# A change to a kernel

A Trainium2 kernel in raw Bass. Each change is traced through the code before it is run; then its result is given, and at the end why.

## The inputs

From the reference program:

~~~python
D_MODEL = 1024
BATCH = 1
SEQ = 256
DEPTH = 2
HEAD_DIM = 64
N_SB = 6
N_DSA = 6
N_IDX = 8
IDX_DIM = 64
TOPK_MAX = 256
N_HG = 4
HG_DK = 128
HG_DV = 64
D_FF = 4 * D_MODEL
ROPE_THETA = 500000.0
ROT_DIM = HEAD_DIM // 4
Q_BLOCK = 128
HG_CHUNK = 64
EPS = 1e-6
F_MIN = 1e-12
NEG = -1e30
W_SB = N_SB * HEAD_DIM
W_DSA = N_DSA * HEAD_DIM
W_HF = N_HG * HG_DK
W_HV = N_HG * HG_DV
IDX_SCALE = (IDX_DIM * N_IDX) ** -0.5
SPLITS = (W_SB, W_SB, W_SB,
          W_DSA, HEAD_DIM, HEAD_DIM,
          N_IDX * IDX_DIM, IDX_DIM, N_IDX,
          W_HF, W_HF, W_HV, W_HV,
          D_MODEL, D_MODEL, D_MODEL)
D_IN = sum(SPLITS)
DEPTH_2 = 1
MEM_LEN = 256
GRID_W = 64
NA_HEADS = D_MODEL // (2 * HEAD_DIM)
NA_WIN_ROWS = 8
NA_WIN_COLS = 16
DIL_PAIRS = ((128, 1), (512, 4), (2048, 16))
DIL_GROUPS = len(DIL_PAIRS)
DIL_HEADS_PER_GROUP = D_MODEL // (4 * HEAD_DIM)
DIL_HEADS = DIL_GROUPS * DIL_HEADS_PER_GROUP
DIL_BLOCK = 128
MEM_HEADS = 4
T5_BUCKETS = 32
T5_MAX_DIST = 1024
def setup_inputs(seed=0):
    out = dict(first_inputs(seed))
    for name, value in second_inputs(seed + 1).items():
        if name != "x":
            out[name + "_2"] = value
    return out
def setup_inputs(seed=0):
    import zlib
    import numpy as np
    out = dict(_drawn_inputs(seed))
    spreads = {}
    factors = {'norm_mix': 3.234,
     'qn_dsa': 5.829,
     'kn_dsa': 6.961,
     'hgrn_lb': 3.562,
     'hgrn_onorm': 4.469,
     'g_mix_2': 8.0,
     'qk_gain_2': 4.251,
     't5_table_2': 4.041,
     'g_mem_2': 8.0,
     'b_r1_2': 64.0,
     'b_r2_2': 34.768,
     'na_rpb_2': 4.558,
     'g_ffn_2': 8.0}
    for name, (base, spread) in spreads.items():
        noise = np.random.default_rng([zlib.crc32(name.encode()), seed]).standard_normal(out[name].shape)
        drawn = base * np.exp(spread * noise) if base else spread * noise
        out[name] = jnp.asarray(drawn.astype(out[name].dtype))
    for name, factor in factors.items():
        out[name] = (out[name] * factor).astype(out[name].dtype)
    return out
~~~

## The kernel

This version passes the check below. Parts that the changes do not touch are left out, as marked.

~~~python
import math
from contextlib import ExitStack
import numpy as np
import concourse.bass as bass
from concourse import mybir
F32 = mybir.dt.float32
U32 = mybir.dt.uint32
ALU = mybir.AluOpType
ACT = mybir.ActivationFunctionType
AX = mybir.AxisListType
P = 128
T = 256
NT = T // P
D = 1024
KD = D // P
DEPTH = 2
HD = 64
# ... lines 18 to 20 left out
N_SB, N_DSA, N_IDX, N_HG, HG_DV, HG_CHUNK = 6, 6, 8, 4, 64, 64
# ... lines 22 to 24 left out
COL = {}
# ... lines 26 to 33 left out
D_FF = 4 * D
NF = D_FF // P
NA_HEADS, DIL_HPG, DIL_G, MEM_HEADS = 8, 4, 3, 4
IN2 = 4096
GRID = 64
N_EXP, N_GRP, EPG = 32, 4, 8
D_EXP = 512
DIL = ((128, 1), (512, 4), (2048, 16))
SLOTS = 4
CAP = 32
# ... lines 44 to 58 stand in the diff
FM = {n: (n, w - 1) for n, _, w in PROJ[-4:]}
def projections(l):
    return [p for p in PROJ if l == 0 or p[0] != "kv"]
# ... lines 62 to 74 left out
def attn_steps(n):
    s = []
    for u in range(n + 3):
        for kind, v in (("dl", u), ("dn", u - 1), ("dt", u - 2), ("dp", u - 3)):
# ... lines 79 to 84 stand in the diff
DOWN_THERE = (("m7", "m2"), ("m3", "m6"))
UP_ORDER = ("m1", "m5", "m4", "m2", "m6", "m3", "m7")
UP_PLACE = {"m2": ("ux", 0), "m6": ("ux", 1), "m3": ("ux", 2), "m7": ("ux", 3),
# ... lines 88 to 90 left out
def mixer_steps():
# ... lines 92 to 96 left out
    half = N_IDX // 2
# ... lines 98 to 116 left out
MIX = mixer_steps()
BESIDE_HEADS = [s[1] for s in MIX[MIX.index(("z", 0)):MIX.index(("u", 2))] if s[0] == "g"]
class Banks:
# ... lines 120 to 133 stand in the diff
        assert key not in self.at, key
        self.at[key] = (b, self.uses[b], self.fulls[b] if told else None)
        self.uses[b] += 1
        self.fulls[b] += told
    def bank(self, key):
        return self.at[key][0]
    def full(self, key):
        b, _, f = self.at[key]
        return self.full_sem[b], f + 1
    def freed(self, key):
        b, u, _ = self.at[key]
        return self.free_sem[b], u + 1
    def before(self, key):
        b, u, _ = self.at[key]
        return self.free_sem[b], u
def build(nc, a, out):
    ctx = ExitStack()
    with ctx:
        ctx.enter_context(nc.allow_non_contiguous_dma(reason="parameter columns of a few KiB"))
        def sb(name, shape, dt=F32):
            return ctx.enter_context(nc.sbuf_tensor(name, shape, dt))
        def sem(name):
            return ctx.enter_context(nc.semaphore(name))
        CW = a["c_main"].shape[1]
        FIRST = P + DEPTH * KD
        ring = sb("ring", [P, SLOTS, KD, 512])
        x = sb("x", [P, NT, D])
        own_slot = sb("own_slot", [P, KD, 512])
        hT = sb("hT", [P, KD, T])
        small = sb("small", [P, 512])
        REGION = 27584
        region = sb("region", [P, REGION + CW])
        cst = region[:, REGION:REGION + CW]
        class Cutter:
            def __init__(self, tile, end, at=0):
                self.tile, self.end, self.at = tile, end, at
            def cut(self, *dims):
                n = math.prod(dims)
                v = self.tile[:, self.at:self.at + n]
                self.at += n
                assert self.at <= self.end, self.at
                if len(dims) == 2:
                    v = v.rearrange("p (a b) -> p a b", a=dims[0])
                elif len(dims) == 3:
                    v = v.rearrange("p (a b c) -> p a b c", a=dims[0], b=dims[1])
                return v
        CST = Cutter(region, REGION + CW, REGION)
# ... lines 181 to 183 left out
        negtri, negones = c_(P), c_(P)
# ... lines 185 to 190 left out
        at_live = CST.at
        F0 = at_live - REGION
        ident = c_(P)
# ... lines 194 to 196 left out
        qkg = c_(6)
# ... lines 198 to 204 left out
        ss, sd, rs = s_(7, NT), s_(7, NT), s_(7, NT)
# ... lines 206 to 218 left out
        A = Cutter(region, REGION)
        sqT, skT, sv = A.cut(3, T), A.cut(3, T), A.cut(NT, 384)
# ... lines 221 to 240 left out
        osT, odT, ohT = A.cut(3, T), A.cut(3, T), A.cut(2, T)
        prb = [Cutter(region, REGION, at_sbA + 512 * j).cut(512) for j in range(3)]
        prT = [A.cut(512) for _ in range(2)]
# ... lines 244 to 250 left out
        mem_kv = Cutter(region, REGION, at_f + 3072).cut(NT, 512)
# ... lines 252 to 264 left out
        h_sums = M.cut(4, 4, P)
        M.at = REGION - 4096
        a_sums = [M.cut(5, 2, P) for _ in range(2)]
# ... lines 268 to 284 stand in the diff
        def oT2(c):
# ... lines 286 to 292 stand in the diff
        xg, yslot = X.cut(KD, P), X.cut(D)
        quad_hid, aTq = X.cut(512), X.cut(4, P)
        gateT = yslot[:, 512:768]
        wslot = [ring[:, j, :, :] for j in range(SLOTS)]
        at_put = X.at
        rl = X.cut(NT, 36)
        grp = [X.cut(NT, N_GRP) for _ in range(6)]
        fine = {n: X.cut(NT, N_EXP) for n in (1, 3, 4, 0, 2, 5)}
# ... lines 301 to 314 stand in the diff
        sgm = [S.cut(T) for _ in range(2)]
        hm = [S.cut(T) for _ in range(4)]
        zeros = S.cut(P)
        overflow = sb("overflow", [1, 8], mybir.dt.int32)
        psum = [ctx.enter_context(nc.psum_tensor(f"bank{b}", [P, 512], F32)) for b in range(8)]
        NA_ROW = NA_HEADS * 15 * 31
        kv_dram = nc.dram_tensor("mem_kv_rows", [P, NT * 512], F32, kind="Internal").ap()
        na_dram = nc.dram_tensor("na_bias_rows", [GRID, NA_ROW], F32, kind="Internal").ap()
        t5_row_dram = nc.dram_tensor("t5_rows", [12, 512], F32, kind="Internal").ap()
        t5_dram = nc.dram_tensor("t5_bias_rows", [12, P, 512], F32, kind="Internal").ap()
        gate_dram = nc.dram_tensor("gate_rows", [N_EXP, T], F32, kind="Internal").ap()
        bank_full = [sem(f"bank{b}_full") for b in range(8)]
        bank_free = [sem(f"bank{b}_free") for b in range(8)]
        slot_full = [sem(f"slot{j}_full") for j in range(MSLOTS)]
# ... lines 329 to 348 left out
        chunk_at = {c[0]: n for n, c in enumerate(chunks)}
# ... lines 350 to 358 left out
        def slot(n):
            return ring[:, n % SLOTS, :, :]
        bk = Banks(bank_full, bank_free)
        last_use = [None] * NCH
        def used(chunk, key):
            last_use[chunk_at[chunk]] = bk.full(key)
        def give_turns(l, name, half):
            for j in (2 * half, 2 * half + 1):
                bk.give((l, name, j))
        for l in range(DEPTH):
# ... lines 369 to 383 left out
            for s in MIX:
# ... lines 385 to 388 left out
                elif s[0] == "g":
                    bk.give((l,) + s, long=s[1] in BESIDE_HEADS)
                    if s[1] % 4 == 3:
                        used((l, ("g", s[1] // 4)), (l,) + s)
# ... lines 393 to 401 stand in the diff
                elif s[0] == "dt":
                    bk.give((l, "dt", s[1], 0))
                elif s[0] == "dp" and s[1] % 2 == 0:
# ... lines 405 to 434 left out
        class Attention:
            def __init__(self, tag, first, duos, prb, prT, pair_out):
                self.tag, self.first, self.duos = tag, first, duos
                self.prb, self.prT, self.pair_out = prb, prT, pair_out
            def parts(self, u):
                return [(0, 2), (2, 3)] if len(self.duos[u][0]) == 3 else [(0, 1)]
            def in_parts(self, u):
                return sum(len(d[0]) > 1 for d in self.duos[:u + 1])
        def heads_of(bufs, col):
            return [[b[:, col + HD * hh:col + HD * hh + HD] for b in bufs] for hh in range(2)]
        dsa, dpl = [], N_DSA // 2 * NT
        for l in range(DEPTH):
            duos = []
            for u in range(dpl):
# ... lines 449 to 455 stand in the diff
        for pair in PAIR_ORDER:
# ... lines 457 to 502 stand in the diff
        give_turns(2, "h2T", 1)
        bk.give((2, "rank"))
        bk.give_at((2, "gateT"), 7)
# ... lines 506 to 508 left out
        for q in range(QUADS):
# ... lines 510 to 526 left out
            for c in range(3):
                n_used += 1
                exp_last.append((expert_chunk_used, n_used))
# ... lines 530 to 537 stand in the diff
            [[[bk.freed((l, w, n, i) if w == "wo" else (l, w, DOWN_THERE[n][i])) for i in range(NT)] for n in range(2)]
             for l, w in ((0, "wo"), (0, "down"), (1, "wo"), (1, "down"), (2, "wo"))]
        mem_there = [[(mem_loaded, 16)] * NT] * 2
# ... lines 541 to 548 left out
        N_MIX, N_MEM, N_MLP, N_P, N_FFN = (0, 3), 1, (2, 4), 5, 6
# ... lines 550 to 563 left out
        def load_chunk(queue, m):
# ... lines 565 to 575 left out
            if c < 8:
                r0 = 256 * (c % 4)
                src = a["w1_2" if c < 4 else "w3_2"][0, es, r0:r0 + 256, :].rearrange("e (p k) n -> p e (k n)", p=P)
            else:
                r0 = P * (c - 8)
                src = a["w2_2"][0, es, r0:r0 + P, :].rearrange("e p n -> p e n")
            if j != HALVES:
                queue.dma_start(dst, src).then_inc(exp_arrive[m][0], 16)
            else:
                for h in range(2):
                    queue.dma_start(two_halves[h], src[:, 2 * h:2 * h + 2, :]).then_inc(exp_arrive[m][0], 16)
        def load_expert(queue, q, ex):
            src = a[("w1_2", "w3_2", "w2_2")[q % 3]][0, bass.ds(ex, 1), :, :].rearrange("e (k p) n -> p (e k) n", p=P)
            dst = wslot[q]
            if q % 3 == 2:
                dst = dst.rearrange("p k n -> p (k n)").rearrange("p (k n) -> p k n", k=4)
            queue.dma_start(dst, src).then_inc(slot_full[q], 16)
        def load_expert_chunks(queue):
# ... lines 594 to 601 stand in the diff
                elif EXP_SLOT[m] < SLOTS:
                    queue.wait_ge(*last_use[NCH - SLOTS + (EXP_SLOT[m] - NCH) % SLOTS])
                else:
                    queue.wait_ge(*bk.freed((2, "pair", KD - 1)))
# ... lines 606 to 608 left out
        def _(sp):
            sp.dma_start(cst[:, F0:F0 + FIRST], a["c_main"][:, F0:F0 + FIRST]).then_inc(first_loaded, 16)
            rows = a["x"].rearrange("b (i p) d -> p (b i) d", p=P)
            first = a["w_in"][0, :, COL["dq"]:COL["dq"] + 512].rearrange("(k p) n -> p k n", p=P)
            sp.dma_start(x[:, :, 0:512], rows[:, :, 0:512]).then_inc(x_loaded, 16)
            sp.dma_start(slot(0)[:, 0:4, :], first[:, 0:4, :]).then_inc(first_half_loaded, 16)
            sp.dma_start(x[:, :, 512:1024], rows[:, :, 512:1024]).then_inc(x_late_loaded, 16)
            sp.dma_start(slot(0)[:, 4:8, :], first[:, 4:8, :]).then_inc(arrive[0][0], 16)
            for n, (_, l, name, r0, kt, c0, w) in enumerate(chunks):
# ... lines 618 to 623 left out
                if n >= SLOTS:
                    sp.wait_ge(*last_use[n - SLOTS])
                s = slot(n)
                if name == "w_br":
                    k = 0
                    for part, kk in (("w_br_sb", 3), ("w_br_dsa", 3), ("w_br_hgrn", 2)):
                        src = a[part][l, :, c0:c0 + w].rearrange("(k p) n -> p k n", p=P)
                        sp.dma_start(s[:, k:k + kk, 0:w], src).then_inc(arrive[n][0], 16)
# ... lines 632 to 696 left out
        def _(pe):
            mm, turn = nc.tensor.matmul, nc.tensor.transpose
            def bank_of(key):
                if bk.at[key][1]:
                    pe.wait_ge(*bk.before(key))
                return psum[bk.bank(key)]
            def full(ins, key):
                ins.then_inc(bank_full[bk.bank(key)], 1)
            def arrived(chunk):
                n = chunk_at[chunk]
                pe.wait_ge(*arrive[n])
                return slot(n)
            def wait_freed(keys):
                last = {}
                for k in keys:
                    s, v = bk.freed(k)
                    last[bk.bank(k)] = max(v, last.get(bk.bank(k), 0))
                for b in sorted(last):
                    pe.wait_ge(bank_free[b], last[b])
            def turn_half(n, half):
                src, there, (l, name), _, _, _ = norms[n]
                for w in there[half]:
                    pe.wait_ge(*w)
                for j in (2 * half, 2 * half + 1):
                    b = bank_of((l, name, j))
                    for k in (2 * j, 2 * j + 1):
                        for i in range(NT):
                            c = T * (k % 2) + P * i
                            t = turn(b[:, c:c + P], src[:, i, k * P:(k + 1) * P], ident)
                    full(t, (l, name, j))
# ... lines 727 to 735 left out
            def token_major(key, w, act, i, halves=(0, 1)):
                b, cols = bank_of(key) if 0 in halves else psum[bk.bank(key)], w.shape[2]
                for k in range(4 * halves[0], 4 * halves[-1] + 4):
                    t = mm(b[:, 0:cols], act(k)[:, i * P:(i + 1) * P], w[:, k, :],
                           start=(k == 0), stop=(k == KD - 1))
                if 1 in halves:
                    full(t, key)
            def first_rows(n, keys, w, act):
                turned(n, 0)
                if n == 0:
                    pe.wait_ge(first_half_loaded, 16)
                token_major(keys[0], w, act, 0, (0,))
                turn_half(n, 1)
                token_major(keys[1], w, act, 1, (0,))
                turned(n, 1)
                if n == 0:
                    pe.wait_ge(*arrive[0])
                for i in range(NT):
                    token_major(keys[i], w, act, i, (1,))
            def h_tile(k):
# ... lines 756 to 758 left out
            def attention(at, kind, u):
                segs, i, _ = at.duos[u]
                U = at.first + u
                if kind == "dl":
                    for part, (g0, g1) in enumerate(at.parts(u)):
                        b = [bank_of((at.tag, "dl", u, part, hh)) for hh in range(2)]
                        for g in range(g0, g1):
                            q, kk, _ = segs[g]
                            for hh in range(2):
                                r = slice(HD * hh, HD * hh + HD)
                                t = mm(b[hh][:, T * (g - g0):T * (g - g0) + T], q[r, i * P:(i + 1) * P], kk[r, :],
                                       start=True, stop=True)
                                if g == g1 - 1:
# ... lines 772 to 778 stand in the diff
                            for kt in range(NT):
                                c = T * (len(segs) * hh + g) + P * kt
                                t = turn(b[:, T * hh + P * kt:T * hh + P * kt + P], p[:, c:c + P], ident)
                        full(t, (at.tag, "dt", u, g))
                elif kind == "dp":
                    key = (at.tag, "pair", u // 2)
                    b = bank_of(key) if u % 2 == 0 else psum[bk.bank(key)]
                    wait_freed([(at.tag, "dt", u, g) for g in range(len(segs))])
# ... lines 787 to 796 left out
            for l in range(DEPTH):
# ... lines 798 to 818 left out
                for s in MIX:
# ... lines 820 to 831 left out
                    elif kind in FM:
                        rows = [slice(HD * hh, HD * hh + HD) for hh in range(2)]
# ... lines 834 to 846 left out
                    elif kind == "z":
                        c = s[1]
# ... lines 849 to 870 stand in the diff
                        if c == 0:
                            wait_freed([(l, "sv", 0), (l, "sv", 1)])
# ... lines 873 to 989 left out
                for c4 in range(8):
# ... lines 991 to 998 left out
                    for m in PRODUCTS:
# ... lines 1000 to 1005 left out
                                   start=(c4 == 0 and t2 == 0), stop=(c4 == 7 and t2 == 1))
                        if c4 == 7:
# ... lines 1008 to 1045 stand in the diff
                    mm(psum[b][:, :], ident, oT2_rows, start=True, stop=True)
            oT2_rows = PP[:, 0, 0:512]
            token_major((2, "router", 0), wr, h_tile, 0, (0,))
# ... lines 1049 to 1197 left out
        def _(act):
# ... lines 1199 to 1204 left out
            def read(key):
                act.wait_ge(*bk.full(key))
                return psum[bk.bank(key)]
            def free(ins, key):
                ins.then_inc(bank_free[bk.bank(key)], 1)
            def norm(n):
# ... lines 1211 to 1224 left out
                else:
                    link(t)
                    A_(sd[:, n, :], ss[:, n, :], ACT.Sqrt, bias=eps_c, scale=1.0 / D).then_inc(ss_ready, 1)
            def seg_square(j):
                buf, col, nh, g, sc, c = segments[j]
                w = nh * HD
                for i in range(NT):
                    keys = [(0, "kv", i)] if j == 0 else \
                        [(2, "p", cc, i) for cc in range(col // 512, (col + w - 1) // 512 + 1)]
                    for k in keys:
                        act.wait_ge(*bk.freed(k))
                if j >= 1:
                    act.wait_ge(seg_sums, j)
                src = buf[:, :, col:col + w]
                dst = (squares if j else mem_squares)[:, 0:NT * w].rearrange("p (i f) -> p i f", i=NT)
                A_(dst, src, ACT.Square).then_inc(seg_squared, 1)
            def seg_sqrt(j):
                nh = segments[j][2]
                act.wait_ge(seg_sums, j + 1)
                A_(seg_sd[:, :, 0:nh], seg_ss[:, :, 0:nh], ACT.Sqrt, bias=eps_c, scale=1.0 / HD).then_inc(seg_std, 1)
            def attention(at, kind, u):
                segs, i, _ = at.duos[u]
                U, w = at.first + u, T * len(at.duos[u][0])
                if kind == "dl":
                    if len(at.parts(u)) > 1:
                        act.wait_ge(rowmax_ready, at.in_parts(u))
# ... lines 1251 to 1257 stand in the diff
                elif kind == "dt":
                    if U >= 2:
                        act.wait_ge(probsT_used, U - 1)
# ... lines 1261 to 1263 left out
                elif kind == "dp" and u % 2 == 1:
                    act.wait_ge(probsT_used, U + 1)
# ... lines 1266 to 1268 left out
            for l in range(DEPTH):
# ... lines 1270 to 1304 left out
                for s in MIX:
# ... lines 1306 to 1341 left out
                    elif kind == "u":
                        two = sbL[:, 2 * s[1]:2 * s[1] + 2, :]
                        for h in (2 * s[1], 2 * s[1] + 1):
                            act.wait_ge(*bk.freed((l, "u", h)))
# ... lines 1346 to 1361 left out
                    elif kind == "on":
                        act.wait_ge(o_sums, l + 1)
                        A_(sd8, ss8, ACT.Sqrt, bias=eps_c, scale=1.0 / HD).then_inc(o_std, 1)
# ... lines 1365 to 1370 left out
                for n in range(16):
                    c, t2 = n // 2, n % 2
                    A_(corners[t2][:, 6, :], read((l, "uy", c, t2))[:, 0:P], ACT.Copy).then_inc(m1_copied, 1)
                    act.wait_ge(*bk.freed((l, "uy", c, t2)))
                    four = corners[t2][:, 0:4, :]
                    link(A_(four, four, ACT.Relu))
# ... lines 1377 to 1400 stand in the diff
                A_(dst[:, 2 * j, :], b[:, 0:T], ACT.Copy, scale=gain[:, 2 * j:2 * j + 1])
                free(A_(dst[:, 2 * j + 1, :], b[:, T:2 * T], ACT.Copy, scale=gain[:, 2 * j + 1:2 * j + 2]), (2, "h2T", j))
            for half in range(2):
                for i in range(NT):
# ... lines 1405 to 1407 left out
                    act.wait_ge(*there[half][i])
# ... lines 1409 to 1413 left out
            A_(sd[:, N_FFN, :], ss[:, N_FFN, :], ACT.Sqrt, bias=eps_c, scale=1.0 / D).then_inc(ss_ready, 1)
            act.wait_ge(rs_ready, N_FFN + 1)
            act.wait_ge(*bk.full((2, "h2T", 3)))
            for i in range(NT):
                A_(x[:, i, :], x[:, i, :], ACT.Copy, scale=rs[:, N_FFN, i:i + 1]).then_inc(h_rows_ready, 1)
# ... lines 1419 to 1447 left out
        def _(dve):
# ... lines 1449 to 1454 left out
            def read(key):
                dve.wait_ge(*bk.full(key))
                return psum[bk.bank(key)]
            def free(ins, key):
                ins.then_inc(bank_free[bk.bank(key)], 1)
# ... lines 1460 to 1463 left out
            def norm(n):
# ... lines 1465 to 1476 left out
                if n in N_MIX:
# ... lines 1478 to 1481 left out
                    V.tensor_scalar(rs_idx[:, l, :], rs[:, n, :], IDX_SCALE, None, ALU.mult).then_inc(rs_ready, 1)
                else:
                    V.tensor_copy(sd[:, n, :], rs[:, n, :]).then_inc(rs_ready, 1)
# ... lines 1485 to 1492 left out
            def seg_sum(j):
                buf, col, nh, g, sc, c = segments[j]
                w = nh * HD
                dve.wait_ge(seg_squared, j + 1)
                src = (squares if j else mem_squares)[:, 0:NT * w].rearrange("p (i h d) -> p i h d", i=NT, h=nh)
                V.tensor_reduce(seg_ss[:, :, 0:nh], src, AX.X, ALU.add).then_inc(seg_sums, 1)
            def seg_norm(j):
                buf, col, nh, g, sc, c = segments[j]
                dve.wait_ge(seg_std, j + 1)
                link(V.reciprocal(seg_r[:, :, 0:nh], seg_sd[:, :, 0:nh]))
                if sc != 1.0:
                    link(V.tensor_scalar(seg_r[:, :, 0:nh], seg_r[:, :, 0:nh], sc, None, ALU.mult))
                v = buf[:, :, col:col + nh * HD].rearrange("p i (h d) -> p i h d", h=nh)
                for i in range(NT):
                    t = V.tensor_tensor(v[:, i], v[:, i], bc(seg_r[:, i, 0:nh].unsqueeze(2), [nh, HD]), ALU.mult)
# ... lines 1508 to 1514 stand in the diff
                        for g in range(len(at.duos[u - 3][0])):
                            dve.wait_ge(*bk.full((at.tag, "dt", u - 3, g)))
                    if U >= 3:
                        dve.wait_ge(exps_ready, U - 2)
                    if len(parts) == 1:
                        for hh in range(2):
                            key = (at.tag, "dl", u, 0, hh)
                            free(V.tensor_tensor_reduce(out=p[:, w * hh:w * hh + w], in0=read(key)[:, 0:T], in1=bias[hh][0],
                                                        scale=-1.0, scalar=3.0e38, op0=ALU.add, op1=ALU.min,
# ... lines 1524 to 1539 left out
                elif kind == "dn":
                    dve.wait_ge(exps_ready, U + 1)
# ... lines 1542 to 1617 left out
            for l in range(DEPTH):
# ... lines 1619 to 1809 left out
                        free(V.tensor_tensor(xs, read((l, "wo", n, i))[:, :], xs, ALU.add), (l, "wo", n, i))
# ... lines 1811 to 1813 left out
                V.tensor_scalar(neg_rs, rs[:, N_MLP[l], :], -1.0, None, ALU.mult).then_inc(neg_rs_ready, 1)
# ... lines 1815 to 1829 left out
                        t = V.scalar_tensor_tensor(out=xs, in0=b[:, :], scalar=by, in1=xs, op0=ALU.mult, op1=ALU.add)
                    free(t, (l, "down", m))
                    own((l, "down", m))
# ... lines 1833 to 1860 stand in the diff
                    free(V.tensor_tensor(xs, read((2, "wo", n, i))[:, :], xs, ALU.add), (2, "wo", n, i))
                    if n and not i:
                        _, _, _, gain, dst, _ = norms[N_FFN]
                        b = read((2, "h2T", 1))
                        V.tensor_scalar(dst[:, 2, :], b[:, 0:T], gain[:, 2:3], None, ALU.mult)
                        free(V.tensor_scalar(dst[:, 3, :], b[:, T:2 * T], gain[:, 3:4], None, ALU.mult), (2, "h2T", 1))
            _, _, _, gain, dst, _ = norms[N_FFN]
# ... lines 1868 to 1873 left out
            V.tensor_reduce(ss[:, N_FFN, :], ss_ffn, AX.X, ALU.add).then_inc(ffn_summed, 1)
            ffn_rows(3)
            dve.wait_ge(ss_ready, N_FFN + 1)
            V.reciprocal(rs[:, N_FFN, :], sd[:, N_FFN, :]).then_inc(rs_ready, 1)
            dve.wait_ge(rs_ready, N_FFN + 1)
# ... lines 1879 to 2023 left out
    cols.append(np.eye(P, dtype=f))
# ... lines 2025 to 2061 left out
~~~

## The check

Each version is built for the chip and then run in the instruction-level simulator with its race detector on. The run must end, and the outputs must be finite and agree with the reference within bounds. A version can fail by a data race, a semaphore race, a deadlock, NaN or inf, wrong values, a read of memory that it has not written, or a refusal by the build. The simulator fills memory that was never written with NaN and refuses most reads of bytes that still belong to an earlier tile.

## Change 1, to the kernel above

~~~diff
--- before.py
+++ after.py
@@ -44,15 +44,15 @@
 QUADS = N_EXP // 4
 QCH = 12
 MSLOTS = 12
-EXP_SLOT = (11, 3, 0, 9, 4, 5, 6, 7, 8, 1, 10, 2)
+EXP_SLOT = (8, 9, 11, 3, 0, 6, 7, 4, 5, 1, 10, 2)
 HALVES = 10
 OWN = 11
 DMA_SCRATCH = 2048
 RING = 6
-PAIR_ORDER = (0, 4, 1, 6, 2, 5, 3, 7)
-P_ORDER = (0, 1, 3, 4, 5, 7, 2, 6)
-PT_BEHIND = {5: range(0, 4), 6: range(4, 10), 7: range(10, 12)}
-PT_NEEDS = {5: 3, 6: 5, 7: 6}
+PAIR_ORDER = (4, 5, 0, 1, 2, 3, 6, 7)
+P_ORDER = (3, 4, 5, 7, 6, 0, 1, 2)
+PT_NEEDS = (5, 5, 6, 6, 2, 2, 2, 3, 3, 3, 4, 1)
+DIL_UNITS, NA_UNITS = 4, 12
 PT_GAIN = (0, 0, 1, 1, 2, 2, 2, 3, 3, 3, 4, 5)
 PROJ = (("d", 512, 2), ("iq", 512, 2), ("ik", 72, 2), ("kv", 512, 2), ("hi", 256, 2), ("hg", 256, 2), ("sv", 384, 2),
         ("hf", 512, 4), ("hq", 512, 4), ("sk", 384, 3), ("sq", 384, 3))
@@ -79,6 +79,34 @@
             if 0 <= v < n:
                 s.append((kind, v))
     return s
+def block2_steps():
+    def p(c, i):
+        return [("p", c, i, half) for half in range(2)]
+    def turns(*pairs):
+        return [("pt", c2) for c2 in pairs]
+    def unit(u):
+        return [st for st in (("dl", u), ("dn", u - 1), ("dt", u - 2), ("dp", u - 3))
+                if (st[1] >= NA_UNITS - 8) and st[1] < 16]
+    def w(n, i, *ks):
+        return [("w", n, i, k) for k in ks]
+    s = p(4, 0) + p(4, 1) + [("sg", 1)] + p(5, 0) + p(5, 1) + [("sg", 2)] + turns(4, 5, 6)
+    s += p(7, 0) + p(7, 1) + [("sg", 3)] + turns(7, 8, 9) + [("nb",), ("tb",)]
+    p6, p0, p1, p2 = [p(c, 0) + p(c, 1) for c in (6, 0, 1, 2)]
+    s += [p6[0], ("dl", 0), p6[1], ("dl", 1), ("dn", 0), p6[2], ("dl", 2), ("dn", 1), ("dt", 0)]
+    s += [p6[3], ("dl", 3), ("dn", 2), ("dt", 1), p0[0], ("dp", 0), ("dn", 3), ("dt", 2)]
+    s += [p0[1], ("dp", 1), ("dt", 3), p0[2], ("dp", 2), p0[3], ("dp", 3), ("sg", 4)]
+    s += p1[:3] + turns(0, 1) + p1[3:] + [("sg", 5)] + p2[:2] + turns(2, 3) + [p2[2], ("tb",)]
+    s += unit(4) + [p2[3]] + unit(5) + turns(10, 11)
+    fill = {6: w(0, 0, 4), 7: w(0, 1, 4), 8: w(0, 0, 5), 9: w(0, 1, 5)}
+    for k in range(4):
+        fill[10 + 2 * k], fill[11 + 2 * k] = w(0, 0, k), w(0, 1, k)
+    for u in range(6, 19):
+        four = unit(u)
+        s += four[:1] + fill.get(u, []) + four[1:]
+    s += w(0, 0, 6) + w(0, 1, 6) + w(1, 0, 4, 5, 0, 1) + w(0, 0, 7) + w(0, 1, 7) + w(1, 0, 2, 3, 6, 7)
+    return s + [("th",)] + w(1, 1, 4, 5, 0, 1, 2, 3, 6, 7)
+B2 = block2_steps()
+WO_FIRST, WO_LAST = 4, 7
 PRODUCTS = ("m1", "m4", "m5", "m2", "m7", "m3", "m6")
 ADDS = {"m1": ((0, 0, 1), (1, 1, 1)), "m4": ((0, 0, 1), (1, 0, 1)), "m5": ((0, 0, -1), (0, 1, 1)),
         "m2": ((1, 0, 1), (1, 1, -1)), "m7": ((0, 0, 1),), "m3": ((0, 1, 1), (1, 1, 1)), "m6": ((1, 1, 1),)}
@@ -120,14 +148,14 @@
     def __init__(self, full, free):
         self.full_sem, self.free_sem = full, free
         self.uses, self.fulls = [0] * 8, [0] * 8
-        self.turn, self.long_turn = 0, 0
+        self.turn, self.long_turn, self.ring = 0, 0, RING
         self.at = {}
     def give(self, key, long=False, told=True):
         if long:
             b = RING + self.long_turn % 2
             self.long_turn += 1
         else:
-            b = self.turn % RING
+            b = self.turn % self.ring
             self.turn += 1
         self.give_at(key, b, told)
     def give_at(self, key, b, told=True):
@@ -268,17 +296,29 @@
         C = Cutter(region, REGION)
         xn2, aux = C.cut(NT, D), C.cut(NT, D)
         PP, kv = C.cut(NT, IN2), C.cut(NT, 512)
-        PT = C.cut(24, T)
-        na_bias = C.cut(NA_HEADS, 6, GRID)
-        dil_bias = C.cut(12, 384)
+        zero_bias = C.cut(T)
+        def slot_at(j):
+            return at_live - 4096 * (HALVES - j)
+        assert C.at <= slot_at(6)
+        C6, C7 = Cutter(region, slot_at(7), slot_at(6)), Cutter(region, slot_at(8), slot_at(7))
+        PT = {c2: C6.cut(2, T) for c2 in (4, 5, 6, 7, 8, 9, 2, 3)}
+        na_bias = C7.cut(NA_HEADS, 6, GRID)
+        PT |= {c2: C7.cut(2, T) for c2 in (0, 1)}
+        PT |= {10 + j: PP[:, 1, 512 * j:512 * j + 512].rearrange("p (a t) -> p a t", a=2) for j in range(2)}
+        dil_bias = Cutter(region, REGION, slot_at(8)).cut(12, 384)
+        def PTt(c):
+            return PT[c // 2][:, c % 2, :]
+        own_flat = own_slot[:, :, :].rearrange("p k n -> p (k n)")
         xn2_flat = xn2.rearrange("p i d -> p (i d)")
         aux_flat = aux.rearrange("p i d -> p (i d)")
-        PT_flat = PT.rearrange("p c t -> p (c t)")
         hT_flat = hT[:, :, :].rearrange("p k t -> p (k t)")
-        prb2 = [hT_flat[:, 0:1536], xn2_flat[:, 0:1536], PP[:, 0, 1536:3072]]
         prT2 = [aux_flat[:, 0:1536], PP[:, 1, 1536:3072]]
-        zero_bias = aux_flat[:, 1536:1792]
-        squares = xn2_flat[:, 0:1536]
+        dil_out = aux_flat[:, 1536:2048]
+        squares = own_flat[:, 1536:3072]
+        def prb2(u):
+            if u % 3 == 0:
+                return (own_flat if u < DIL_UNITS else hT_flat)[:, 0:1536]
+            return xn2_flat[:, 0:1536] if u % 3 == 1 else PP[:, 0, 1536:3072]
         gT_flat = gT.rearrange("p m t -> p (m t)")
         t5_onehot, t5_tab = gT_flat[0:32, 2048:3584], gT_flat[0:32, 5120:5132]
         t5_rows = gT_flat[0:4, 3584:5120]
@@ -286,7 +326,7 @@
             if c < 4:
                 return PP[:, 0, T * c:T * c + T]
             if c < 6:
-                return hT_flat[:, 1536 + T * (c - 4):1536 + T * (c - 3)]
+                return dil_out[:, T * (c - 4):T * (c - 3)]
             return xn2_flat[:, 1536 + T * (c - 6):1536 + T * (c - 5)]
         X = Cutter(region, REGION)
         ffn_squares = X.cut(NT, D)
@@ -301,14 +341,13 @@
         put = Cutter(region, at_put + 72 + 48 + 192, at_put).cut(T)
         one = [X.cut(NT, 1) for _ in range(12)]
         pick = X.cut(NT, P)
-        at_six = X.at + 2 * 4096
-        wslot += [X.cut(KD, 512) for _ in range(5)]
-        wslot.append(Cutter(region, at_live, at_live - 4096).cut(KD, 512))
+        assert X.at <= slot_at(SLOTS)
+        at_six = slot_at(6)
+        wslot += [Cutter(region, at_live, slot_at(j)).cut(KD, 512) for j in range(SLOTS, HALVES)]
         x_out = Cutter(region, at_live, at_live - 4096).cut(NT, D)
         two_halves = [ffn_squares.rearrange("p i d -> p (i d)").rearrange("p (e f) -> p e f", e=2),
                       hT_flat.rearrange("p (e f) -> p e f", e=2)]
         wslot += [None, own_slot[:, :, :]]
-        assert X.at <= at_live - 4096
         S = Cutter(region, at_six + 4096 + P, at_six)
         aT = [S.cut(4, T) for _ in range(2)]
         gate = [S.cut(T) for _ in range(2)]
@@ -393,9 +432,12 @@
                 elif s[0] == "t5" and l == 0:
                     for g in range(DIL_G):
                         bk.give((2, "t5", g))
-                elif s[0] in ("z", "u"):
+                elif s[0] == "z":
                     for h in (2 * s[1], 2 * s[1] + 1):
-                        bk.give((l, s[0], h))
+                        bk.give((l, "z", h))
+                elif s[0] == "u":
+                    for h in (2 * s[1], 2 * s[1] + 1):
+                        bk.give_at((l, "u", h), bk.bank((l, "z", h)))
                 elif s[0] == "dl":
                     for hh in range(2):
                         bk.give((l, "dl", s[1], 0, hh))
@@ -449,7 +491,7 @@
                 pair, i = u // 2, u % 2
                 v = [[dv[:, kt, :] for kt in range(NT)]] * 2
                 duos.append(([(RT[:, pair, :], RT[:, 3, :], v)], i, [[negsel[:, i, :]]] * 2))
-            dsa.append(Attention(l, l * dpl, duos, prb, prT, lambda pair: odT[:, pair, :]))
+            dsa.append(Attention(l, l * dpl, duos, lambda u: prb[u % 3], prT, lambda pair: odT[:, pair, :]))
         PPi, kvi = [PP[:, kt, :] for kt in range(NT)], [kv[:, kt, :] for kt in range(NT)]
         dil_rows = dil_bias.rearrange("p (g h) c -> p g h c", g=DIL_G)
         duos2 = []
@@ -457,46 +499,51 @@
             for i in range(NT):
                 if pair < 4:
                     m0 = 2 - 2 * i
-                    segs = [(PT[:, pair, :], PT[:, 4 + pair, :], heads_of(PPi, 1024 + P * pair))]
+                    segs = [(PTt(pair), PTt(4 + pair), heads_of(PPi, 1024 + P * pair))]
                     bias = [[na_bias[:, 2 * pair + hh, m0:m0 + 4, :].rearrange("p m c -> p (m c)")] for hh in range(2)]
                 elif pair < 6:
                     c0 = P - P * i
-                    segs = [(PT[:, 8 + 2 * g + pair - 4, :], PT[:, 14 + 2 * g + pair - 4, :],
+                    segs = [(PTt(8 + 2 * g + pair - 4), PTt(14 + 2 * g + pair - 4),
                              heads_of(PPi, 3072 + 256 * g + P * (pair - 4))) for g in range(DIL_G)]
                     bias = [[dil_rows[:, 0:2, 2 * (pair - 4) + hh, c0:c0 + T], dil_rows[:, 2, 2 * (pair - 4) + hh, c0:c0 + T]]
                             for hh in range(2)]
                 else:
-                    segs = [(PT[:, 14 + pair, :], PT[:, 16 + pair, :], heads_of(kvi, 256 + P * (pair - 6)))]
+                    segs = [(PTt(14 + pair), PTt(16 + pair), heads_of(kvi, 256 + P * (pair - 6)))]
                     bias = [[zero_bias]] * 2
                 duos2.append((segs, i, bias))
         att2 = Attention(2, DEPTH * dpl, duos2, prb2, prT2, lambda n: oT2(PAIR_ORDER[n]))
-        ATT2_STEPS = attn_steps(len(duos2))
-        for n, c in enumerate(P_ORDER):
-            for i in range(NT):
-                bk.give((2, "p", c, i))
-                if n == 0 and i == 0:
-                    give_turns(2, "hT", 1)
-            used((2, ("p", c)), (2, "p", c, 1))
-            if n == 7:
-                for hh in range(2):
-                    bk.give((2, "dl", 0, 0, hh))
-            for c2 in PT_BEHIND.get(n, ()):
-                bk.give((2, "pt", c2))
-        for s in ATT2_STEPS[1:]:
-            if s[0] == "dl":
-                for part in range(len(att2.parts(s[1]))):
+        bk.give((2, "p", P_ORDER[0], 0))
+        give_turns(2, "hT", 1)
+        bk.give((2, "p", P_ORDER[0], 1))
+        used((2, ("p", P_ORDER[0])), (2, "p", P_ORDER[0], 1))
+        for st in B2:
+            if st[0] == "p" and st[3] == 0:
+                bk.give((2,) + st[:3])
+                if st[2] == 1:
+                    used((2, ("p", st[1])), (2,) + st[:3])
+            elif st[0] == "pt":
+                bk.give((2,) + st)
+            elif st[0] == "dl":
+                if st[1] == DIL_UNITS:
+                    bk.ring = 4
+                for part in range(len(att2.parts(st[1]))):
                     for hh in range(2):
-                        bk.give((2, "dl", s[1], part, hh))
-            elif s[0] == "dt":
-                for g in range(len(duos2[s[1]][0])):
-                    bk.give((2, "dt", s[1], g))
-            elif s[0] == "dp" and s[1] % 2 == 0:
-                bk.give((2, "pair", s[1] // 2), long=True, told=False)
+                        bk.give((2, "dl", st[1], part, hh))
+            elif st[0] == "dt":
+                for g in range(len(duos2[st[1]][0])):
+                    bk.give((2, "dt", st[1], g))
+            elif st[0] == "dp" and st[1] % 2 == 0:
+                bk.give((2, "pair", st[1] // 2), long=True, told=False)
+            elif st[0] == "w" and st[3] == WO_FIRST:
+                _, n, i, _ = st
+                if n == 0:
+                    bk.give_at((2, "wo", 0, i), 4 + i)
+                else:
+                    bk.give((2, "wo", 1, i))
+            elif st[0] == "th":
+                bk.ring = RING
+                give_turns(2, "h2T", 0)
         for n in range(2):
-            for i in range(NT):
-                if n and i:
-                    give_turns(2, "h2T", 0)
-                bk.give((2, "wo", n, i))
             used((2, ("wo", n)), (2, "wo", n, 1))
         for i in range(NT):
             bk.give((2, "router", i))
@@ -530,8 +577,8 @@
             exp_last.append(bk.full((2, "eo", q, 1)))
         ROUNDS = N_EXP // 2
         base2 = list(bk.uses)
-        segments = [(mem_kv, 0, 4, 5, 1.0, 0), (PP, 0, 8, 0, 0.125, 0), (PP, 512, 8, 1, 1.0, 1),
-                    (PP, 1536, 12, 2, 0.125, 4), (PP, 2304, 12, 3, 1.0, 5), (PP, 3840, 4, 4, 0.125, 7)]
+        segments = [(mem_kv, 0, 4, 5, 1.0, 0), (PP, 1536, 12, 2, 0.125, 4), (PP, 2304, 12, 3, 1.0, 5),
+                    (PP, 3840, 4, 4, 0.125, 7), (PP, 0, 8, 0, 0.125, 0), (PP, 512, 8, 1, 1.0, 1)]
         tiles2 = [(PP, 128 * c) for c in range(8)] + [(PP, 1536 + 128 * c) for c in range(12)] + \
                  [(PP, 3840), (PP, 3968), (kv, 0), (kv, 128)]
         x_there = [[[(x_loaded, 16)] * NT, [(x_late_loaded, 16)] * NT]] + \
@@ -594,8 +641,13 @@
             for m in range(QUADS * QCH):
                 if m >= MSLOTS:
                     queue.wait_ge(*exp_last[m - MSLOTS])
+                elif EXP_SLOT[m] in (8, 9):
+                    queue.wait_ge(*bk.freed((2, "dl", DIL_UNITS - 1, 1, 1)))
                 elif EXP_SLOT[m] == OWN:
-                    pass
+                    queue.wait_ge(*bk.full((2, "dt", DIL_UNITS - 1, DIL_G - 1)))
+                    queue.wait_ge(seg_sums, len(segments))
+                elif EXP_SLOT[m] in (6, 7):
+                    queue.wait_ge(*bk.freed((2, "dl", NA_UNITS - 1, 0, 1)))
                 elif EXP_SLOT[m] == HALVES:
                     queue.wait_ge(ffn_squared, 2 * NT)
                     queue.wait_ge(*bk.freed((2, "router", NT - 1)))
@@ -772,7 +824,7 @@
                                     full(t, (at.tag, "dl", u, part, hh))
                 elif kind == "dt":
                     pe.wait_ge(probs_ready, U + 1)
-                    p = at.prb[U % 3]
+                    p = at.prb(u)
                     for g in range(len(segs)):
                         b = bank_of((at.tag, "dt", u, g))
                         for hh in range(2):
@@ -849,22 +901,18 @@
                         wait_freed([(l, n, c) for n in ("sq", "sk")])
                         b = [bank_of((l, "z", 2 * c + hh)) for hh in range(2)]
                         for hh, r in enumerate(rows):
-                            mm(b[hh][:, 0:T], skT[r, c, 0:P], sqT[r, c, :], start=True, stop=True)
+                            mm(b[hh][:, 0:T], skT[r, c, 0:P], sqT[r, c, :], start=True, stop=False)
                         for hh, r in enumerate(rows):
-                            t = mm(b[hh][:, T:T + P], skT[r, c, P:T], sqT[r, c, P:T], start=True, stop=True)
+                            t = mm(b[hh][:, T:T + P], skT[r, c, P:T], sqT[r, c, P:T], start=False, stop=True)
                             full(t, (l, "z", 2 * c + hh))
                     elif kind == "u":
                         pe.wait_ge(sp_ready, l * 3 + s[1] + 1)
                         c = s[1]
                         b = [bank_of((l, "u", 2 * c + hh)) for hh in range(2)]
-                        for hh, r in enumerate(rows):
-                            mm(b[hh][:, 0:T], skT[r, c, 0:P], sqT[r, c, :], start=True, stop=False)
-                        for hh, r in enumerate(rows):
-                            mm(b[hh][:, T:T + P], skT[r, c, P:T], sqT[r, c, P:T], start=False, stop=False)
                         for hh in range(2):
                             L = sbL[:, 2 * c + hh, :]
-                            mm(b[hh][:, 0:384], negtri, L, start=False, stop=False)
-                            t = mm(b[hh][:, P:T], negones, L[:, T:T + P], start=False, stop=True)
+                            mm(b[hh][:, 0:384], negtri, L, start=False, stop=False, skip_group_check=True)
+                            t = mm(b[hh][:, P:T], negones, L[:, T:T + P], start=False, stop=True, skip_group_check=True)
                             full(t, (l, "u", 2 * c + hh))
                     elif kind == "o":
                         c = s[1]
@@ -1008,38 +1056,50 @@
                             full(t, key)
                     if c4 < 7:
                         t.then_inc(down_chunk_used, 1)
-            for n, c in enumerate(P_ORDER):
-                w, keys = arrived((2, ("p", c))), [(2, "p", c, i) for i in range(NT)]
-                if n == 0:
-                    first_rows(N_P, keys, w, h_tile)
-                else:
-                    for i in range(NT):
-                        token_major(keys[i], w, h_tile, i)
-                if n == 7:
-                    wait_freed([(2, "pt", c2) for c2 in (0, 2)])
-                    attention(att2, "dl", 0)
-                if n in PT_BEHIND:
-                    pe.wait_ge(seg_normed, PT_NEEDS[n])
-                    if n == 7:
+            first_rows(N_P, [(2, "p", P_ORDER[0], i) for i in range(NT)], arrived((2, ("p", P_ORDER[0]))), h_tile)
+            for st in B2:
+                kind = st[0]
+                if kind == "p":
+                    _, c, i, half = st
+                    w = arrived((2, ("p", c))) if i == 0 and half == 0 else slot(chunk_at[(2, ("p", c))])
+                    token_major((2, "p", c, i), w, h_tile, i, (half,))
+                elif kind == "pt":
+                    c2 = st[1]
+                    pe.wait_ge(seg_normed, PT_NEEDS[c2])
+                    if c2 == 11:
                         pe.wait_ge(kv_loaded, 16)
-                    for c2 in PT_BEHIND[n]:
-                        b = bank_of((2, "pt", c2))
-                        for j in range(2):
-                            buf, col = tiles2[2 * c2 + j]
-                            for i in range(NT):
-                                t = turn(b[:, T * j + i * P:T * j + (i + 1) * P], buf[:, i, col:col + P], ident)
-                        full(t, (2, "pt", c2))
-            wait_freed([(2, "pt", c2) for c2 in range(12)])
-            wait_freed([(2, "p", c, i) for c in range(8) for i in range(NT)])
-            for kind, u in ATT2_STEPS[1:]:
-                attention(att2, kind, u)
-            wait_freed([(2, "pair", pr) for pr in range(KD)])
-            for n in range(2):
-                w = arrived((2, ("wo", n)))
-                for i in range(NT):
-                    if n and i:
-                        turn_half(N_FFN, 0)
-                    token_major((2, "wo", n, i), w, oT2, i)
+                    b = bank_of((2, "pt", c2))
+                    for j in range(2):
+                        buf, col = tiles2[2 * c2 + j]
+                        for i in range(NT):
+                            t = turn(b[:, T * j + i * P:T * j + (i + 1) * P], buf[:, i, col:col + P], ident)
+                    full(t, (2, "pt", c2))
+                elif kind in ("dl", "dt", "dp"):
+                    if st == ("dl", 0):
+                        wait_freed([(2, "pt", c2) for c2 in range(4, 10)])
+                    elif st == ("dp", 0):
+                        wait_freed([(2, "p", c, i) for c in (7, 6) for i in range(NT)])
+                    elif st == ("dl", DIL_UNITS):
+                        wait_freed([(2, "pt", c2) for c2 in range(4)])
+                    elif st == ("dp", DIL_UNITS):
+                        wait_freed([(2, "p", 2, i) for i in range(NT)])
+                    elif st == ("dl", NA_UNITS):
+                        wait_freed([(2, "pt", c2) for c2 in (10, 11)])
+                    attention(att2, kind, st[1])
+                elif kind == "w":
+                    _, n, i, k = st
+                    key = (2, "wo", n, i)
+                    if k == WO_FIRST and i == 0:
+                        arrived((2, ("wo", n)))
+                    b = bank_of(key) if k == WO_FIRST else psum[bk.bank(key)]
+                    if n == 0 and i == 0:
+                        wait_freed([(2, "pair", PAIR_ORDER.index(k))])
+                    t = mm(b[:, :], oT2(k)[:, i * P:(i + 1) * P], slot(chunk_at[(2, ("wo", n))])[:, k, :],
+                           start=(k == WO_FIRST), stop=(k == WO_LAST))
+                    if k == WO_LAST:
+                        full(t, key)
+                elif kind == "th":
+                    turn_half(N_FFN, 0)
             turned(N_FFN, 0)
             def spin(b, n):
                 for _ in range(n):
@@ -1251,7 +1311,7 @@
                     for hh in range(2):
                         if len(at.parts(u)) == 1:
                             act.wait_ge(*bk.freed((at.tag, "dl", u, 0, hh)))
-                        p = at.prb[U % 3][:, w * hh:w * hh + w]
+                        p = at.prb(u)[:, w * hh:w * hh + w]
                         t = A_(p, p, ACT.Exp, bias=nmax[:, U % 3, hh:hh + 1], scale=1.0 if len(segs) > 1 else -1.0,
                                accum_out=esum[:, U % 3, hh:hh + 1])
                     t.then_inc(exps_ready, 1)
@@ -1377,24 +1437,25 @@
                     A_(tiles[:, c, t2], four.rearrange("p (f i) t -> p f (i t)", f=2), ACT.Square).then_inc(hid_ready, 1)
             norm(N_P)
             act.wait_ge(rs_ready, N_P + 1)
-            for n, c in enumerate(P_ORDER):
-                if n == 7:
+            def projected(c, i):
+                free(A_(PP[:, i, 512 * c:512 * c + 512], read((2, "p", c, i))[:, :], ACT.Copy, scale=rs[:, N_P, i:i + 1]),
+                     (2, "p", c, i))
+            for i in range(NT):
+                projected(P_ORDER[0], i)
+            for st in B2:
+                if st[0] == "p" and st[3] == 1 and P_ORDER.index(st[1]) % 2 == 0:
+                    projected(st[1], st[2])
+                elif st[0] == "sg":
+                    seg_square(st[1])
+                    seg_sqrt(st[1])
+                elif st[0] == "tb":
                     A_(lb_m[:, 0:1], eps_c, ACT.Exp)
-                if n % 2 == 0:
-                    for i in range(NT):
-                        free(A_(PP[:, i, 512 * c:512 * c + 512], read((2, "p", c, i))[:, :], ACT.Copy,
-                                scale=rs[:, N_P, i:i + 1]), (2, "p", c, i))
-                for j in range(1, len(segments)):
-                    if segments[j][5] == c:
-                        seg_square(j)
-                        seg_sqrt(j)
-                for c2 in PT_BEHIND.get(n, ()):
-                    if c2 % 2 == 0:
-                        src = read((2, "pt", c2))[:, :].rearrange("p (j t) -> p j t", j=2)
-                        gain = qkg[:, PT_GAIN[c2]:PT_GAIN[c2] + 1]
-                        free(A_(PT[:, 2 * c2:2 * c2 + 2, :], src, ACT.Copy, scale=gain), (2, "pt", c2))
-            for kind, u in ATT2_STEPS:
-                attention(att2, kind, u)
+                elif st[0] == "pt" and st[1] % 2 == 0:
+                    c2 = st[1]
+                    src = read((2, "pt", c2))[:, :].rearrange("p (j t) -> p j t", j=2)
+                    free(A_(PT[c2], src, ACT.Copy, scale=qkg[:, PT_GAIN[c2]:PT_GAIN[c2] + 1]), (2, "pt", c2))
+                elif st[0] in ("dl", "dt", "dp"):
+                    attention(att2, st[0], st[1])
             src, there, _, gain, dst, _ = norms[N_FFN]
             def ffn_rows(j):
                 b = read((2, "h2T", j))
@@ -1508,7 +1569,7 @@
                 t.then_inc(seg_normed, 1)
             def attention(at, kind, u):
                 segs, i, bias = at.duos[u]
-                U, w, p = at.first + u, T * len(at.duos[u][0]), at.prb[(at.first + u) % 3]
+                U, w, p = at.first + u, T * len(at.duos[u][0]), at.prb(u)
                 parts = at.parts(u)
                 if kind == "dl":
                     if u >= 3:
@@ -1833,28 +1894,26 @@
             norm(N_P)
             dve.wait_ge(rs_ready, N_P + 1)
             link(V.memset(zero_bias, 0.0))
-            for n, c in enumerate(P_ORDER):
-                if n % 2 == 1:
-                    for i in range(NT):
-                        free(V.tensor_scalar(PP[:, i, 512 * c:512 * c + 512], read((2, "p", c, i))[:, :],
-                                             rs[:, N_P, i:i + 1], None, ALU.mult), (2, "p", c, i))
-                for j in range(1, len(segments)):
-                    if segments[j][5] == c:
-                        seg_sum(j)
-                        seg_norm(j)
-                if n == 5:
+            for st in B2:
+                if st[0] == "p" and st[3] == 1 and P_ORDER.index(st[1]) % 2 == 1:
+                    _, c, i, _ = st
+                    free(V.tensor_scalar(PP[:, i, 512 * c:512 * c + 512], read((2, "p", c, i))[:, :],
+                                         rs[:, N_P, i:i + 1], None, ALU.mult), (2, "p", c, i))
+                elif st[0] == "sg":
+                    seg_sum(st[1])
+                    seg_norm(st[1])
+                elif st[0] == "nb":
                     dve.wait_ge(bias_loaded, BIASES)
                     nb = na_bias.rearrange("p h m c -> p (h m) c")
                     link(V.tensor_tensor(nb, nb, bc(nawin.unsqueeze(1), [6 * NA_HEADS, GRID]), ALU.add))
-                if n == 7:
-                    attention(att2, "dl", 0)
-                for c2 in PT_BEHIND.get(n, ()):
-                    if c2 % 2 == 1:
-                        src = read((2, "pt", c2))[:, :].rearrange("p (j t) -> p j t", j=2)
-                        gain = qkg[:, PT_GAIN[c2]:PT_GAIN[c2] + 1]
-                        free(V.tensor_scalar(PT[:, 2 * c2:2 * c2 + 2, :], src, gain, None, ALU.mult), (2, "pt", c2))
-            for kind, u in ATT2_STEPS[1:]:
-                attention(att2, kind, u)
+                elif st[0] == "pt" and st[1] % 2 == 1:
+                    c2 = st[1]
+                    src = read((2, "pt", c2))[:, :].rearrange("p (j t) -> p j t", j=2)
+                    free(V.tensor_scalar(PT[c2], src, qkg[:, PT_GAIN[c2]:PT_GAIN[c2] + 1], None, ALU.mult), (2, "pt", c2))
+                elif st[0] in ("dl", "dn"):
+                    if st == ("dl", 6):
+                        dve.wait_ge(*bk.full((2, "p", P_ORDER[-1], 1)))
+                    attention(att2, st[0], st[1])
             for n in range(2):
                 for i in range(NT):
                     xs = x[:, i, 512 * n:512 * n + 512]
~~~

### Trace

1. Inventory, in diff order.
- Constants: EXP_SLOT, PAIR_ORDER, P_ORDER, PT_NEEDS; PT_BEHIND goes; DIL_UNITS and NA_UNITS arrive.
- `block2_steps`/`B2`: one interleaved list of projection halves, turns, attention units and wo partial sums.
- `Banks`: `self.ring` replaces RING and can change.
- Region: PT, na_bias and dil_bias move into slots 6 to 9; PT 10 and 11 go into PP; squares and `prb2(0)`, `prb2(3)` go into own_slot; `dil_out` goes into aux.
- wslot 4..9 are anchored at `slot_at(j)`.
- Banks of "u" equal those of "z".
- Block-2 bank giving follows B2; wo(0,i) gets banks 4 and 5.
- Segments are reordered; expert loads get new waits.
- PE: z/u accumulation, then the B2 loop. ACT and DVE: B2 loops.

2. Space. C takes 2048+2048+8192+1024+256 = 13568 floats, against `assert C.at <= slot_at(6)`. The before version asserted X.at + 5*4096 <= at_live - 4096. The printed X cuts alone reach about 5.9K, so at_live is at least about 30.4K and slot_at(6) at least about 14.0K. C6 holds 8*512 = 4096, exactly full. C7 holds 3072+1024 = 4096, exactly full. dil_bias ends at at_live-3584, which must not exceed 27584; the constant widths are left out, so this limit cannot be totalled.

3. Does "u" still have its logits? z: `start=True` on columns 0:256 clears the bank's bits, then 256:384 with `start=False` overwrites clear bits. ACT and DVE accesses do not change bits, as the Trainium skill's PSUM page says, so u's `start=False` matmuls add onto z. u waits for z's free through `before`. Whether another ring user lands in that bank between them depends on the MIX lines, which are left out; nothing printed shows one.

4. Segments against PT_NEEDS. Segment 1 covers columns 1536:2304 (chunks 3, 4), and sg 1 follows p(4). Segment 2 needs 4 and 5, segment 3 needs 7, segment 4 needs 0, segment 5 needs 1; each sg stands after its chunk. Turns 4..6 need count 2, 7..9 need 3, 10 needs 4, 0..1 need 5, 2..3 need 6, 11 needs 1. The table `(5, 5, 6, 6, 2, 2, 2, 3, 3, 3, 4, 1)` agrees.

5. PT 10 overwrites PP[:,1,0:512]. Its copy reads a bank that PE fills after turns 0..3, and matmuls complete in program order. The old q/k columns are therefore already consumed.

6. Probability buffers. `prb2(3)` reuses own_flat behind DVE's wait on dt 0. `prb2(6)` writes hT, and DVE waits `bk.full((2, "p", P_ORDER[-1], 1))`, the last reader of hT. The OWN load waits for dt 3's last full and for `seg_sums` 6, covering both own_slot users. Slots 8 and 9 wait for dl 3, the last dil_bias reader. Slots 6 and 7 wait for dl 11, the last na_bias and NA PT reader.

7. Ring accounting in B2. Now that p is split into halves, can the ring return to a bank whose p is still open? `p(c, i)` yields halves 0 and 1, so p6 = [(6,0,0), (6,0,1), (6,1,0), (6,1,1)]. A bank is given at half 0; `full` fires only under `if 1 in halves`.
- First trip: p6[0] takes bank r. dl 0 has three segments, so `parts` is [(0,2),(2,3)] and it takes 2*2 = 4 banks, r+1..r+4. p6[1] then closes r. Five gives fit in six banks.
- dl 1 takes r+5, r, r+1, r+2. Its predecessors are all closed and get freed.

8. Next trip. The list reads `p6[2], ("dl", 2), ("dn", 1), ("dt", 0)]` and then `s += [p6[3], ...`. Between the two halves of p(6,1) stand dl 2 and dt 0.
- With p(6,1) in bank r' = r+3: dl 2 is unit 2, pair 5, still `pair < 6` with DIL_G = 3 segments, so it takes r'+1, r'+2, r'+3, r'+4.
- dt 0 gives `for g in range(len(duos2[st[1]][0]))`, three banks: g=0 takes r'+5, g=1 takes r'+6 = r' modulo 6, g=2 takes r'+1.
- `bk.ring` is still RING = 6; it becomes 4 only at dl 4. None of these gives is long, so banks 6 and 7 give no relief.

9. What does PE do at dt 0, g=1? `b = bank_of((at.tag, "dt", u, g))` executes `pe.wait_ge(*bk.before(key))`: bank r' must have been freed once for every earlier use, p(6,1) included. P_ORDER.index(6) = 4 is even, so that free comes from ACT's `projected(6, 1)`, whose `read` waits for `bk.full((2, "p", 6, 1))`. That full is attached to the half-1 matmul, p6[3], which follows dt 0 on the PE queue. The last half cannot be issued while PE waits.

10. Could another increment meet the wait? Every free of bank r' answers one use in order, and the count required is the number of uses before the dt key. Earlier uses supply all but one; later uses come behind PE's block. There is no substitute, and timing does not matter.

11. Remaining places. In the p0 part, p0[0] to p0[1] has dt 2, three gives plus dp 0 in a long bank, which fits. p0[1] and p0[2] are separate i values. p1[2] to p1[3] has two turns, which fits. p2[2] to p2[3] has unit 4: `bk.ring = 4`, dl 4 with two banks, dt 2 and later already excluded by the `NA_UNITS - 8` filter. From w(0,0,4) on, wo(0,i) holds banks 4 and 5, outside the ring of four. None of these is reached.

12. Weighing. The unseen constants leave a small chance of a build refusal over dil_bias, and the unseen MIX a small chance of a fault in block 1. The cycle PE → free of bank r' → ACT → full of p(6,1) → PE follows entirely from printed lines and holds on every schedule. The forecast is that the run stops in block 2 at dt 0, second group.

Verdict before the run: it deadlocks (chance of passing: 3 in 100).

### Result

The version deadlocked.

~~~text
DeadlockException: Deadlock detected!
simulate(): machine quiescent with 44 timeline(s) still parked — deadlock:
  core 0 I-242: parked on SemWait { wait: SyncWait { sync_type: semaphore, id: 102, ant_name: Some("bank2_full"), wait_mode: sem_ge_imm, wait_value: Some(71), wait_reg: None }, receive_overhead_ns: 0 }
  core 0 I-4183: parked on SemWait { wait: SyncWait { sync_type: semaphore, id: 110, ant_name: Some("bank2_free"), wait_mode: sem_ge_imm, wait_value: Some(71), wait_reg: None }, receive_overhead_ns: 29 }
  core 0 I-565: parked on SemWait { wait: SyncWait { sync_type: semaphore, id: 185, ant_name: Some("gateT_ready"), wait_mode: sem_ge_imm, wait_value: Some(1), wait_reg: None }, receive_overhead_ns: 8 }
  core 0 I-7188: parked on SemWait { wait: SyncWait { sync_type: semaphore, id: 102, ant_name: Some("bank2_full"), wait_mode: sem_ge_imm, wait_value: Some(72), wait_reg: None }, receive_overhead_ns: 8 }
~~~

## Trying a fix

Steps 7 to 10 found this. I-4183 waits for `bank2_free` 71, owed by p(6,1); I-242's `bank2_full` 71 and I-7188's 72 fit p(6,1) and dt 0, group 1. `p6[3]` must precede dt 0. `p2[3]` needs the same before `bk.ring = 4` renumbers banks.

~~~diff
--- before.py
+++ after.py
@@ -93,9 +93,9 @@
     s += p(7, 0) + p(7, 1) + [("sg", 3)] + turns(7, 8, 9) + [("nb",), ("tb",)]
     p6, p0, p1, p2 = [p(c, 0) + p(c, 1) for c in (6, 0, 1, 2)]
-    s += [p6[0], ("dl", 0), p6[1], ("dl", 1), ("dn", 0), p6[2], ("dl", 2), ("dn", 1), ("dt", 0)]
-    s += [p6[3], ("dl", 3), ("dn", 2), ("dt", 1), p0[0], ("dp", 0), ("dn", 3), ("dt", 2)]
+    s += [p6[0], ("dl", 0), p6[1], ("dl", 1), ("dn", 0), p6[2], ("dl", 2), ("dn", 1), p6[3], ("dt", 0)]
+    s += [("dl", 3), ("dn", 2), ("dt", 1), p0[0], ("dp", 0), ("dn", 3), ("dt", 2)]
     s += [p0[1], ("dp", 1), ("dt", 3), p0[2], ("dp", 2), p0[3], ("dp", 3), ("sg", 4)]
     s += p1[:3] + turns(0, 1) + p1[3:] + [("sg", 5)] + p2[:2] + turns(2, 3) + [p2[2], ("tb",)]
-    s += unit(4) + [p2[3]] + unit(5) + turns(10, 11)
+    s += [p2[3]] + unit(4) + unit(5) + turns(10, 11)
     fill = {6: w(0, 0, 4), 7: w(0, 1, 4), 8: w(0, 0, 5), 9: w(0, 1, 5)}
     for k in range(4):
~~~

Only dl 2's four gives now stand inside p(6,1), so ACT can free bank 2 before dt 0. Thirty gives later p(2,1) also takes bank 2; modulo 4, dl 4 would take banks 3 and 0 or 1 and 2, and closing p(2,1) first removes that doubt. All engines walk the same B2, so counts stay matched. Left-out lines, block 1 values and races in the moved regions, which the deadlock could hide, remain the risk. Chance of passing: 72 in 100.

The patched version passed the check.

The run confirms that the two moves together end the deadlock, and the printed code ties the reported one to `p6[3]`; nothing was run on a chip. The patch cures it and gives up that half as PE work behind dt 0, and `p2[3]` between units 4 and 5. No run tested the second hunk alone. "All engines walk the same B2" is false: PE, ACT and DVE do, the SP queue does not.

## Why change 1 failed

The deciding rule is in the code: `bank_of` makes each key wait for every earlier use of its bank, so a key must be closed before the ring returns to its bank. Before the change each block-2 projection after the first chunk was one `token_major` call over both halves, with no other key between its opening and its full. The first chunk, split in `first_rows`, had only three gives behind its open bank.

A chip would hang too, since the PE queue waits on a semaphore that only its own later matmul can lead to raising. That is not run.

The trace in hindsight. Steps 8 and 9 decided it, with the right cause; bank2 is the open bank r'.

Step 2 holds: the printed X cuts sum to 5904, so at_live is at least 30480 and slot_at(6) at least 14096, and 13568 fits. The build accepted the space, which settles the dil_bias doubt. Step 3 rested partly on left-out MIX lines; the patched version passed with its z and u lines as they were.

Step 11 passed over the renumbering by `bk.ring = 4` while p(2,1) was still open. Whether dl 4 would have met that bank depends on an unprinted turn count. The patched version closes `p2[3]` before unit 4.

To carry over. When a bank's producer is split into halves with other work placed between them, count the ring gives between opening and closing, including multi-segment units and any change of ring size. A return to the open bank blocks the engine that must close it.
